# A change to a kernel

A Trainium2 kernel in raw Bass. Each change is traced through the code before it is run; then its result is given, and at the end why.

## The inputs

From the reference program:

~~~python
D_MODEL = 1024
BATCH = 1
SEQ = 512
DEPTH = 1
DEC_BATCH = 1
DEC_SEQ = 32
PAST_LEN = 1024
CHUNK = 64
N_META = 16
CONV_CH = 512
CONV_WIDTH = 31
SB_HEADS = 8
SB_HEAD_DIM = 64
SB_WIDTH = SB_HEADS * SB_HEAD_DIM
MIX_WIDTH = CONV_CH + SB_WIDTH
IN_WIDTH = 2 * CONV_CH + 3 * SB_WIDTH
Q_BLOCK = 128
N_GROUPS = 4
EXPERTS_PER_GROUP = 8
N_EXPERTS = N_GROUPS * EXPERTS_PER_GROUP
TOP_K = 2
D_EXPERT = 256
EPS = 1e-6
kernel_name = 'hymba_conformer_stickbreak_hmoe_stream'
_drawn_inputs = setup_inputs
def setup_inputs(seed: int = 0) -> dict:
    key = jax.random.key(seed)
    ks = jax.random.split(key, 24)
    f32 = jnp.float32
    nrm = lambda k, shape, s: jax.random.normal(k, shape, f32) * s
    return {
        'x_prompt': nrm(ks[0], (BATCH, SEQ, D_MODEL), 1.0),
        'x_sample': nrm(ks[1], (DEC_BATCH, DEC_SEQ, D_MODEL), 1.0),
        'cache_k': nrm(ks[2], (DEPTH, DEC_BATCH, PAST_LEN, SB_HEADS, SB_HEAD_DIM), 1.0),
        'cache_v': nrm(ks[3], (DEPTH, DEC_BATCH, PAST_LEN, SB_HEADS, SB_HEAD_DIM), 1.0),
        'cache_conv': nrm(ks[4], (DEPTH, DEC_BATCH, CONV_WIDTH - 1, CONV_CH), 0.5),
        'meta_tokens': nrm(ks[5], (N_META, D_MODEL), 1.0),
        'g_mix': 1.0 + nrm(ks[6], (DEPTH, D_MODEL), 0.02),
        'w_in': nrm(ks[7], (DEPTH, D_MODEL, IN_WIDTH), D_MODEL ** -0.5),
        'conv_w': nrm(ks[8], (DEPTH, CONV_WIDTH, CONV_CH), CONV_WIDTH ** -0.5),
        'conv_b': nrm(ks[9], (DEPTH, CONV_CH), 0.02),
        'conv_ln_g': 1.0 + nrm(ks[10], (DEPTH, CONV_CH), 0.02),
        'conv_ln_b': nrm(ks[11], (DEPTH, CONV_CH), 0.02),
        'g_sb': 1.0 + nrm(ks[12], (DEPTH, SB_WIDTH), 0.02),
        'w_out': nrm(ks[13], (DEPTH, MIX_WIDTH, D_MODEL), MIX_WIDTH ** -0.5),
        'g_ffn': 1.0 + nrm(ks[14], (DEPTH, D_MODEL), 0.02),
        'w_router_group': nrm(ks[15], (DEPTH, D_MODEL, N_GROUPS), D_MODEL ** -0.5),
        'b_router_group': nrm(ks[16], (DEPTH, N_GROUPS), 0.01),
        'w_router_expert': nrm(ks[17], (DEPTH, D_MODEL, N_EXPERTS), D_MODEL ** -0.5),
        'b_router_expert': nrm(ks[18], (DEPTH, N_EXPERTS), 0.01),
        'w_expert_in': nrm(ks[19], (DEPTH, N_EXPERTS, D_MODEL, 2 * D_EXPERT), D_MODEL ** -0.5),
        'w_expert_out': nrm(ks[20], (DEPTH, N_EXPERTS, D_EXPERT, D_MODEL), D_EXPERT ** -0.5),
        'g_final': 1.0 + nrm(ks[21], (D_MODEL,), 0.02),
    }
def setup_inputs(seed=0):
    import zlib
    import numpy as np
    out = dict(_drawn_inputs(seed))
    spreads = {}
    factors = {'conv_ln_b': 3.663,
     'g_ffn': 2.726,
     'b_router_group': 8.0,
     'b_router_expert': 4.091,
     'g_final': 2.749}
    for name, (base, spread) in spreads.items():
        noise = np.random.default_rng([zlib.crc32(name.encode()), seed]).standard_normal(out[name].shape)
        drawn = base * np.exp(spread * noise) if base else spread * noise
        out[name] = __import__('jax').numpy.asarray(drawn.astype(out[name].dtype))
    for name, factor in factors.items():
        out[name] = (out[name] * factor).astype(out[name].dtype)
    return out
~~~

## The kernel

This version passes the check below. Parts that the changes do not touch are left out, as marked.

~~~python
from contextlib import ExitStack
import concourse.bass as bass
from concourse import mybir
ALU = mybir.AluOpType
ACT = mybir.ActivationFunctionType
AX = mybir.AxisListType
F32 = mybir.dt.float32
F32R = mybir.dt.float32r
BF16 = mybir.dt.bfloat16
I32 = mybir.dt.int32
U32 = mybir.dt.uint32
P = 128
D = 1024
KD = D // P
CC = 512
NI = CC // P
HEADS, HD = 8, 64
META, SEQ, TS, PAST = 16, 512, 32, 1024
TP = META + SEQ
S0 = TP + 16
COLS = S0 + TS
HALF = COLS // 2
DENSE = TP + TS
PROJ = DENSE // 2
ROWS = [P, P, P, P, COLS - 4 * P]
NC = len(ROWS)
TAPS = 31
HIST = TAPS - 1
UW = HIST + TP + HIST + TS
US = HIST + TP
EPS = 1e-6
# ... lines 32 to 36 left out
PAIRS = NE // 2
RING = 3
WI_SLOTS, WO_SLOTS, ROW_BUFS = 7, 7, 1
HALVED = 2
# ... lines 41 to 49 stand in the diff
MORE_TURNED, MORE_XT, MORE_GU, MORE_SIL, MORE_ACT, MORE_ACT_TURNED, MORE_ACT_T, MORE_ROWS, MORE_SCALED = range(1, 10)
MORE = MORE_SCALED
def build(nc, x_prompt, x_sample, cache_k, cache_v, cache_conv, meta, g_mix, w_in, conv_w, conv_b,
          ln_g, ln_b, g_sb, w_out, g_ffn, w_rg, b_rg, w_re, b_re, w_ei, w_eo, g_fin,
          y_p, y_s, nk_p, nv_p, ncv_p, nk_s, nv_s, ncv_s):
    with ExitStack() as ctx:
        def sb(name, shape, dt=F32):
            return ctx.enter_context(nc.sbuf_tensor(name, shape, dt))
        def sem(name):
            return ctx.enter_context(nc.semaphore(name))
        ps = ctx.enter_context(nc.psum_tensor("ps", [P, 8, 512], F32))
# ... lines 61 to 70 left out
        lowf = low[:, :]
# ... lines 72 to 77 left out
        ident = sb("ident", [P, P])
        negs = sb("negs", [P, 2 * P])
        nones = negs[:, P:2 * P]
# ... lines 81 to 84 left out
        vt = sb("vt", [P, 24])
        cwt = sb("cwt", [P, NI, TAPS])
# ... lines 87 to 92 stand in the diff
        qt = qk[:, 0:NI, :]
        kt = qk[:, NI:2 * NI, :]
        h2t = [lowf[:, 4608 + 1024 * b:5632 + 1024 * b].rearrange("p (k t) -> p k t", k=KD) for b in range(2)]
# ... lines 96 to 98 left out
        def part(lo, n):
            return big[:, lo:lo + n]
        win = [part(s * 1024, 1024).rearrange("p (k n) -> p k n", k=KD) for s in range(WSLOTS)]
        wv = part(6144, 4096).rearrange("p (k n) -> p k n", k=KD)
# ... lines 103 to 109 stand in the diff
        ht_lo = low_r[:, 0:4608].rearrange("p (k t) -> p k t", k=KD)
        w_lo = [big_r[:, 1024 * s:1024 * s + 1024].rearrange("p (k n) -> p k n", k=KD) for s in range(WSLOTS)]
# ... lines 112 to 133 stand in the diff
        ko = [lowf[:, 1024 * b:1024 * b + 1024].rearrange("p (c n) -> p c n", c=2) for b in range(2)]
        ko.append(ko[0][:, 0:1, :])
# ... lines 136 to 233 left out
        dve_chain = sem("dve_chain")
        var_ready = sem("var_ready")
        rstd_ready = sem("rstd_ready")
# ... lines 237 to 248 left out
        u_done = sem("u_done")
        qk_done = sem("qk_done")
# ... lines 251 to 256 stand in the diff
        norm_ready = sem("norm_ready")
        ck_turned = sem("ck_turned")
# ... lines 259 to 265 stand in the diff
        left_ready = sem("left_ready")
        w_ready = sem("w_ready")
        w_turned = sem("w_turned")
        wtt_ready = sem("wtt_ready")
        av_done = sem("av_done")
        osq_ready = sem("osq_ready")
        onorm_ready = sem("onorm_ready")
        o_turned = sem("o_turned")
        mixa_ready = sem("mixa_ready")
# ... lines 275 to 281 stand in the diff
        res_done = sem("res_done")
# ... lines 283 to 325 left out
        y_cleared = sem("y_cleared")
        y_loaded = [sem(f"y_loaded{c}") for c in range(NC)]
        gfn_loaded = sem("gfn_loaded")
        sum_ready = sem("sum_ready")
# ... lines 330 to 337 stand in the diff
            return [dict(qb=qb, i=i, n=P * qb + P, lo=512 - P * qb - P) for i in range(NI)]
        def few(unit, q0, p0, keys):
            sts = [dict(few=unit, q0=q0, p0=p0, own=True, n=32, lo=keys, src=kt, k0=q0)]
            for k0 in range(keys - 512, -1, -512):
                sts.append(dict(few=unit, q0=q0, p0=p0, own=False, n=512, lo=k0, src=ckt if unit == 0 else kt, k0=k0))
# ... lines 343 to 349 stand in the diff
        for s, st in enumerate(steps):
            st["s"] = s
        for q, st in enumerate(order):
            st["q"], st["bank"] = q, 2 * ((NQ - 1 - q) % 2)
# ... lines 354 to 364 stand in the diff
            return order[q] if 0 <= q < NQ and "n" in order[q] else None
        def group_at(q):
            return group_end.index(q) if q in group_end else None
# ... lines 368 to 374 stand in the diff
        def each_further_tile(eng, tile, before=lambda: None):
# ... lines 376 to 389 left out
        def _(sp):
# ... lines 391 to 434 left out
            sp.dma_start(nv_p[0, 0, 512:TP].rearrange("t h d -> t (h d)"), v[0:16, 4, :]).then_inc(small_stored, 16)
# ... lines 436 to 445 stand in the diff
                    store_ko(c, ko[b][:, c % 2, :])
            store_kos(0)
            sp.wait_ge(av_done, groups[1][-1]["s"] + 1)
# ... lines 449 to 451 left out
            def load_router():
                sp.wait_ge(av_done, NS)
# ... lines 454 to 462 left out
            def load_wi(e):
                if e >= WI_SLOTS:
                    sp.wait_ge(gu_done, (e - WI_SLOTS) // 2 + 1)
                rows = w_ei[0, e].rearrange("(p k) n -> p k n", p=P)
                if e % WI_SLOTS == 5:
                    for ks, dst in wi5:
                        sp.dma_start(dst, rows[:, ks]).then_inc(wi_loaded[5], 16)
                else:
                    sp.dma_start(wi[e % WI_SLOTS], rows).then_inc(wi_loaded[e % WI_SLOTS], 16)
            def load_one_wo(e):
                if e >= WO_SLOTS:
                    sp.wait_ge(y_done, (e - WO_SLOTS) // 2 + 1)
                sp.dma_start(wo[e % WO_SLOTS], w_eo[0, e].rearrange("(p k) n -> p k n", p=P)).then_inc(wo_loaded[e % WO_SLOTS], 16)
# ... lines 476 to 501 stand in the diff
            sp.wait_ge(h2_stored[1], 16 * 2)
# ... lines 503 to 558 left out
        def _(pool):
# ... lines 560 to 584 left out
            roots = [0]
            def root(t):
                roots[0] += 1
                pool.wait_ge(var_ready, roots[0])
                pool.tensor_tensor(t, t, nhalf[0:t.shape[0], :].broadcast_to(list(t.shape)), ALU.pow).then_inc(rstd_ready, 1)
            for c in range(NC):
# ... lines 591 to 615 stand in the diff
# ... lines 616 to 703 left out
        def _(pe):
# ... lines 705 to 767 left out
            def product(j, half, k, w, h, first, last):
                cols = slice(PROJ * half, PROJ * half + PROJ)
                return pe.matmul(ps[:, proj_bank(j) + half, 0:PROJ], w[:, k, :], h[:, k, cols], start=first, stop=last,
                                 skip_group_check=True)
# ... lines 772 to 803 left out
            def turn_ck(n):
                if n < 2:
                    pe.wait_ge(qk_done, 7 + n)
                else:
                    pe.wait_ge(ckt_ready[n % 2], 1)
                for a in range(2):
                    b = 7 - 2 * n - a
                    for i in range(NI):
                        mm = pe.transpose(ps[:, 4 + 2 * (n % 2) + a, P * i:P * i + P], ckraw[:, b, P * i:P * i + P], ident[:, :])
                mm.then_inc(ck_turned, 1)
            def bank_free(q):
                if q < 2:
                    pe.wait_ge(qk_done, 5 + order[q]["bank"] // 2)
# ... lines 817 to 825 stand in the diff
                if "qb" in st:
                    i, q0 = st["i"], P * st["qb"]
# ... lines 828 to 830 left out
                    for a in range(2):
                        mm = pe.matmul(ps[:, bank + a, n - P:n], identb[:, :], later[:, :], start=False, stop=True,
                                       skip_group_check=True)
# ... lines 834 to 893 left out
            def turn_out(g):
                pe.wait_ge(onorm_ready, g + 1)
                if g == 1:
                    for unit in range(2):
                        mm = pe.transpose(ps[:, O_BANK[g], P * unit:P * unit + P], ot[:, P * unit:P * unit + P], ident[:, :])
                else:
                    for i in range(NI):
                        mm = pe.transpose(ps[:, O_BANK[g], P * i:P * i + P], osb[g % 2][:, P * i:P * i + P], ident[:, :])
                mm.then_inc(o_turned, 1)
            def turn_ko(st):
                bank_free(st["q"])
                for c in ((0, 1), (2, 3), (4,))[st["ko"]]:
                    w = ROWS[c]
# ... lines 907 to 930 stand in the diff
                    mm.then_inc(co_turned, 1)
            LATE = (4, 5, 6, 7, 0, 1, 2, 3)
            def project(c, ks, ns=(0, 1)):
                w = ROWS[c]
                def ready(k):
                    if k < NI and c == 0:
                        pe.wait_ge(mixa_ready, k + 1)
# ... lines 938 to 947 left out
                for n in ns:
                    for k in ks:
                        if n == ns[0]:
                            ready(k)
                        mm = pe.matmul(ps[0:w, OUT_BANK[c] + n, :], mixt[:, k, P * c:P * c + w],
                                       wout[:, k, 512 * n:512 * n + 512], start=k == LATE[0], stop=k == LATE[-1],
                                       skip_group_check=True)
# ... lines 955 to 957 left out
            for q in range(NQ + SUM_LAG):
# ... lines 959 to 966 stand in the diff
                    turn_ck(1)
                elif q in (2, 3):
                    turn_ck(q)
                if step_at(q - TURN_LAG):
# ... lines 971 to 992 stand in the diff
# ... lines 993 to 1053 left out
            def busy(n):
# ... lines 1055 to 1068 stand in the diff
            positions(0)
            project(3, LATE, (1,))
# ... lines 1071 to 1215 left out
        def _(act):
# ... lines 1217 to 1284 left out
            def copy_ck(n):
                b = 6 - 2 * n
                act.wait_ge(ck_turned, n + 1)
                for a in range(2):
# ... lines 1289 to 1305 stand in the diff
                if s >= 2:
# ... lines 1307 to 1309 left out
                act.copy(wtt[s % 2][r, :, 0:n], ps[r, 4:6, 0:n]).then_inc(wtt_ready, 1)
            def copy_ko(st):
                b, bank = st["ko"], st["bank"]
                act.wait_ge(ko_turned, b + 1)
# ... lines 1314 to 1366 stand in the diff
# ... lines 1367 to 1369 left out
                if c < NC - 1:
                    act.copy(h2t[c % 2][:, :, 0:w], turned[:, :, 0:w]).then_inc(h2t_ready, 1)
                    return
                act.copy(h2t[c % 2][:, 0:KD // 2, 0:w], turned[:, 0:KD // 2, 0:w]).then_inc(h2t_ready, 1)
# ... lines 1374 to 1437 left out
        def _(dve):
            chain = [0]
            rooted = [0]
            def halves(t):
                return t.rearrange("p (a t) -> p a t", a=2)
            def link(ins):
                chain[0] += 1
                ins.then_inc(dve_chain, 1)
                dve.wait_ge(dve_chain, chain[0])
# ... lines 1447 to 1512 left out
            high_part(4)
# ... lines 1514 to 1541 stand in the diff
            dve.wait_ge(small_ready, 3)
            lower(3)
            early = list(TAPS_EARLY)
            for i in range(NI):
# ... lines 1546 to 1548 left out
                dve.tensor_tensor(u[:, i, HIST:HIST + PROJ], ps[:, b, 0:PROJ], sg[:, 0:PROJ], ALU.mult).then_inc(conv_done, 1)
                dve.tensor_tensor(u[:, i, HIST + PROJ:HIST + TP], ps[:, b + 1, 0:TP - PROJ], sg[:, PROJ:TP], ALU.mult).then_inc(conv_done, 1)
                dve.tensor_tensor(u[:, i, UW - TS:UW], ps[:, b + 1, TP - PROJ:PROJ], sg[:, TP:DENSE], ALU.mult).then_inc(u_done, 1)
                lower(2 * i + 4)
# ... lines 1553 to 1605 stand in the diff
                    for unit in range(2):
                        lo = 512 + 32 * (1 - unit)
                        ins = dve.tensor_tensor(mixt[:, NI:2 * NI, lo:lo + 32],
                                                ps[:, O_BANK[g], P * unit:P * unit + P].rearrange("p (i t) -> p i t", i=NI),
                                                vt[:, 20:24].unsqueeze(2).broadcast_to([P, NI, 32]), ALU.mult)
                else:
                    c = CHUNK_OF[g]
                    ins = dve.tensor_tensor(mixt[:, NI:2 * NI, P * c:P * c + P],
                                            ps[:, O_BANK[g], :].rearrange("p (i t) -> p i t", i=NI),
                                            vt[:, 20:24].unsqueeze(2).broadcast_to([P, NI, P]), ALU.mult)
                ins.then_inc(mixb_ready, 1)
            def copy_co(b):
                dve.wait_ge(co_turned, b + 1)
                dve.tensor_copy(co[b][0:HIST, :], ps[0:HIST, b, :]).then_inc(co_ready, 1)
            def copy_ck(n):
                b = 6 - 2 * n
                dve.wait_ge(ck_turned, n + 1)
                for a in range(2):
# ... lines 1624 to 1652 stand in the diff
                return t.unsqueeze(2).broadcast_to([P, NC, n])
# ... lines 1654 to 1897 left out
def kernel(**inputs):
# ... lines 1899 to 1904 left out
    for name in _INS:
        a = _np.ascontiguousarray(inputs[name])
        arrays[f"in_{name}"] = a
        args.append(nc.dram_tensor(f"in_{name}", a.shape, _mybir.dt.from_np(a.dtype), kind="ExternalInput").ap())
    for i, shape in enumerate(_OUTS):
        args.append(nc.dram_tensor(f"out_{i}", shape, _mybir.dt.float32, kind="ExternalOutput").ap())
# ... lines 1911 to 1913 left out
~~~

## The check

Each version is built for the chip and then run in the instruction-level simulator with its race detector on. The run must end, and the outputs must be finite and agree with the reference within bounds. A version can fail by a data race, a semaphore race, a deadlock, NaN or inf, wrong values, a read of memory that it has not written, or a refusal by the build. The simulator fills memory that was never written with NaN and refuses most reads of bytes that still belong to an earlier tile. The race detector takes semaphore waits and drains, with what follows from them, as order. Queue order serves between TensorE's matmuls and transposes, except in the row-tile case below; on another engine it does not order a compute instruction's write after an earlier compute instruction's read, whatever the distance. It also counts as data races, when nothing orders them, two engines on one PSUM bank and 32-partition quadrant, reads included; two matmuls from different row tiles of one tiling mode into one bank and quadrant; and two Pool instructions in which different Q7 cores both read or both write the same 16 partitions, the cores being counted from each operand's start partition. A wait on an engine's compute instruction covers its earlier compute instructions. Most reads of SBUF or PSUM bytes last written under another tensor's name are refused, padding included.

## Change 1, to the kernel above

~~~diff
--- before.py
+++ after.py
@@ -41,9 +41,11 @@
 TAPS_EARLY = (10, 13, 13, 9, 9, 9, 9, 9, 13)
 WV_PARTS = 4
 ROUNDED_AT = {1: 1, 2: 2, 0: 3, 3: 4, 4: 5}
-TAPS_STEP = (1,) * 30
-TURN_LAG, SUM_LAG, OUT_LAG = 3, 4, 5
-MEANS_LAG, ROOT_LAG, NORM_LAG, IN_LAG = 6, 7, 8, 9
+STEP_TAPS = 4
+POOL_TAPS = (8, 10, 7)
+PRODUCTS = (1, 1, 1, 1, 2, 1, 1, 2, 1, 1, 2, 2, 1, 2, 1, 2, 1, 1, 1, 1)
+TURN_LAG, SUM_LAG = 2, 3
+SQUARE_LAG, MEANS_LAG, NORM_LAG, OUT_LAG = 4, 4, 6, 7
 WSLOTS = 6
 WARM = 12
 HSLOTS = 3
@@ -87,6 +89,8 @@
         stat = sb("stat", [P, 48])
         stat_o = sb("stat_o", [P, 4])[:, :]
         stat_h = sb("stat_h", [P, HEADS])[:, :]
+        ln_stat = stat[:, 0:NC]
+        carry = stat[:, 5:7]
         nhalf = sb("nhalf", [P, 1])
         bias36 = sb("bias36", [P, NG + NE])
         mixt = ht
@@ -103,7 +107,8 @@
         wv_lo = low_r[:, 4608:8704].rearrange("p (k n) -> p k n", k=KD)
         wv_hi = big_r[:, 10240:14336].rearrange("p (k n) -> p k n", k=KD)
         ckraw = part(10240, 4096).rearrange("p (b c) -> p b c", b=8)
-        conv = part(14336, 4 * (UW - HIST)).rearrange("p (i t) -> p i t", i=NI)
+        CW = UW - HIST
+        conv = part(14336, 4 * CW).rearrange("p (i t) -> p i t", i=NI)
         yc = part(16704, NI * COLS).rearrange("p (i t) -> p i t", i=NI)
         ht_hi = cw_r[:, 0:4608].rearrange("p (k t) -> p k t", k=KD)
         w_hi = [cw_r[:, 4608 + 1024 * s:5632 + 1024 * s].rearrange("p (k n) -> p k n", k=KD) for s in range(HSLOTS)]
@@ -112,22 +117,14 @@
         h1 = [part(21568 + 1024 * b, 1024) for b in range(2)]
         sgm = [part(23616, COLS), part(6144, COLS)]
         vecrow = part(24192, P)
-        lnsq = lowf[:, 0:NI * COLS].rearrange("p (i t) -> p i t", i=NI)
-        lnv = part(12288, COLS)
-        lnt = part(12864, COLS)
-        lnr = part(13440, COLS)
+        lnsq = part(19008, NI * COLS).rearrange("p (i t) -> p i t", i=NI)
         convrow = part(15360, CC)
         histrow = part(15872, CC)
         sq1 = part(14336, D)
         def two(lo):
             return part(lo, 1024).rearrange("p (a t) -> p a t", a=2)
-        keep = [two(1024 * b) for b in range(3)]
         wts = [two(3072 + 1024 * b) for b in range(4)]
         wtt = [two(7168 + 1024 * b) for b in range(2)]
-        def behind(lo, n):
-            return part(lo, 2 * (n + 1)).rearrange("p (a t) -> p a t", a=2)
-        left = [behind(19008 + 1026 * b, 512) for b in range(3)]
-        left_few = [behind(22086, PAST + 32), behind(10240, 512 + 32)]
         osb = [part(9216 + 512 * b, 512) for b in range(2)]
         osq = part(11330, 512)
         ot = part(24200, 256)
@@ -251,6 +248,7 @@
         conv_done = sem("conv_done")
         yc_ready = sem("yc_ready")
         mean_done = sem("mean_done")
+        spread_done = sem("spread_done")
         dev_ready = sem("dev_ready")
         devsq_ready = sem("devsq_ready")
         var_done = sem("var_done")
@@ -259,7 +257,11 @@
         ckt_ready = [sem(f"ckt_ready{r}") for r in range(2)]
         v_done = sem("v_done")
         v_ready = sem("v_ready")
-        ones_ready = sem("ones_ready")
+        tap_done = sem("tap_done")
+        head_mean_ready = sem("head_mean_ready")
+        product_ready = sem("product_ready")
+        pool_tap_done = sem("pool_tap_done")
+        carry_ready = sem("carry_ready")
         z_ready = sem("z_ready")
         keep_ready = sem("keep_ready")
         beta_ready = sem("beta_ready")
@@ -275,7 +277,7 @@
         mixb_ready = sem("mixb_ready")
         ko_turned = sem("ko_turned")
         ko_ready = sem("ko_ready")
-        ko_stored = sem("ko_stored")
+        ko_stored = [sem(f"ko_stored{b}") for b in range(3)]
         co_turned = sem("co_turned")
         co_ready = sem("co_ready")
         small_stored = sem("small_stored")
@@ -330,8 +332,7 @@
         ssq3_ready = sem("ssq3_ready")
         yo_ready = sem("yo_ready")
         yo_stored = sem("yo_stored")
-        lnr_done = sem("lnr_done")
-        lnv_ready = sem("lnv_ready")
+        last_ready = sem("last_ready")
         N_CONST = 14
         EARLY_CONST = 9
         def many(qb):
@@ -343,7 +344,9 @@
             return sts
         groups = [many(0), few(1, 512, 0, 512) + few(0, S0, 32, PAST), many(1), many(2), many(3)]
         CHUNK_OF = (0, 4, 1, 2, 3)
-        order = groups[0] + [dict(ko=0)] + groups[1] + [dict(ko=1)] + groups[2] + [dict(ko=2)] + groups[3] + groups[4]
+        ln_mean, ln_var, ln_spread = dict(ln="mean"), dict(ln="variance"), dict(ln="spread")
+        order = groups[0] + [dict(ko=0)] + groups[1] + [dict(ko=1)] + groups[2] + [dict(ko=2)] + groups[3]
+        order += [ln_mean] + groups[4][0:2] + [ln_var, groups[4][2], ln_spread, groups[4][3]]
         NQ = len(order)
         steps = [st for st in order if "n" in st]
         NS = len(steps)
@@ -354,11 +357,6 @@
         for g, sts in enumerate(groups):
             for n, st in enumerate(sts):
                 st.update(g=g, first=n == 0, last=n == len(sts) - 1)
-        whole = [st for st in steps if "qb" in st]
-        for m, st in enumerate(whole):
-            st.update(left=left[m % 3], before=whole[m - 3] if m >= 3 else None)
-        for st in groups[1]:
-            st["left"] = left_few[st["few"]]
         group_end = [sts[-1]["q"] for sts in groups]
         O_BANK = (6, 7, 6, 7, 6)
         def step_at(q):
@@ -368,7 +366,21 @@
         def mixed(c):
             return CHUNK_OF.index(c) + 1
         OUT_BANK = (2, 4, 6, 2, 6)
+        def tap_order():
+            left, last, units = [TAPS] * NI, None, NI
+            turns = [n for i in range(NI) for n in [i + 1] * TAPS_EARLY[i]]
+            for n in range(NI * TAPS):
+                units = turns[n] if n < len(turns) else NI
+                others = [i for i in range(units) if left[i] and i != last]
+                last = max(others, key=lambda i: left[i]) if others else last
+                yield last, TAPS - left[last]
+                left[last] -= 1
+        taps = list(tap_order())
+        taps_by_dve = sum(TAPS_EARLY) + STEP_TAPS
+        product_of = lambda n: part(592 * (n % 4), CW)
+        tap_before = {n: taps.index((i, j - 1)) for n, (i, j) in enumerate(taps) if j}
         proj_bank = lambda j: 2 * (j % 4)
+        LN_ROOT = NC + 3 + 1
         block = ctx.enter_context(nc.Block())
         def by_partition(t, k):
             return t.rearrange("p (q k) -> p k q", k=k)
@@ -436,10 +448,10 @@
             sp.dma_start(nv_s[0, 0].rearrange("t h d -> t (h d)"), v[32:64, 4, :]).then_inc(small_stored, 16)
             def store_ko(c, t):
                 if c < 4:
-                    sp.dma_start(nk_p[0, 0, P * c:P * c + P].rearrange("t h d -> t (h d)"), t).then_inc(ko_stored, 16)
+                    sp.dma_start(nk_p[0, 0, P * c:P * c + P].rearrange("t h d -> t (h d)"), t).then_inc(ko_stored[c // 2], 16)
                 else:
-                    sp.dma_start(nk_p[0, 0, 512:TP].rearrange("t h d -> t (h d)"), t[0:16, :]).then_inc(ko_stored, 16)
-                    sp.dma_start(nk_s[0, 0].rearrange("t h d -> t (h d)"), t[32:64, :]).then_inc(ko_stored, 16)
+                    sp.dma_start(nk_p[0, 0, 512:TP].rearrange("t h d -> t (h d)"), t[0:16, :]).then_inc(ko_stored[2], 16)
+                    sp.dma_start(nk_s[0, 0].rearrange("t h d -> t (h d)"), t[32:64, :]).then_inc(ko_stored[2], 16)
             def store_kos(b):
                 sp.wait_ge(ko_ready, b + 1)
                 for c in ((0, 1), (2, 3), (4,))[b]:
@@ -476,26 +488,25 @@
             def load_wo(g):
                 for e in (2 * g, 2 * g + 1):
                     load_one_wo(e)
+            sp.wait_ge(mixa_ready, NI)
+            load_wi(0)
             load_router()
+            load_wi(1)
             load_wi(2)
             sp.wait_ge(mixb_ready, NC)
             load_wi(3)
             load_wo(1)
             load_one_wo(5)
             store_small()
-            sp.wait_ge(mixa_ready, NI)
+            load_one_wo(0)
             sp.wait_ge(small_stored, 16 * 8)
-            load_wi(0)
+            load_one_wo(1)
             for c in range(NC):
                 if c == 4:
                     sp.wait_ge(res_done, NC)
                     load_wi(4)
                 sp.wait_ge(h2_ready, c + 1)
                 sp.dma_start(h2_dram[P * c:P * c + ROWS[c], :], h2[c % 2][0:ROWS[c], :]).then_inc(h2_stored[c % 2], 16)
-                if c == 1:
-                    load_wi(1)
-                elif c == 2:
-                    load_wo(0)
             load_wi(6)
             sp.wait_ge(logit_done, NC)
             sp.wait_ge(h2_stored[0], 16 * 3)
@@ -591,25 +602,38 @@
                 root(stat[0:ROWS[c], 24 + c:25 + c])
             pool.wait_ge(v_done, NC)
             pool.memset(zrows, 0.0).then_inc(pool_chain, 1)
-            pool.wait_ge(u_done, NI)
-            for t in left:
-                pool.memset(t[:, :, 512:513], 1.0).then_inc(ones_ready, 1)
-            pool.memset(left_few[0][:, :, PAST + 32:PAST + 33], 1.0).then_inc(ones_ready, 1)
-            pool.wait_ge(ck_turned, 4)
-            pool.memset(left_few[1][:, :, 512 + 32:512 + 33], 1.0).then_inc(ones_ready, 1)
-            def weights(st):
-                s, lo, n = st["s"], st["lo"], st["n"]
-                w = wts[s % 4][:, :, 0:n]
-                pool.wait_ge(beta_ready, s + 1)
-                pool.wait_ge(left_ready, 2 * s + 2)
-                pool.tensor_tensor(w, w, st["left"][:, :, lo + 1:lo + n + 1], ALU.mult).then_inc(w_ready, 1)
-            pool.wait_ge(ones_ready, 5)
-            for q in range(NQ + ROOT_LAG):
-                g = group_at(q - ROOT_LAG)
-                if g is not None:
-                    root(stat_o if g == 1 else stat_h)
-                if step_at(q):
-                    weights(step_at(q))
+            def tap(n):
+                i, j = taps[n]
+                last = tap_before[n]
+                if last < taps_by_dve:
+                    pool.wait_ge(tap_done, last + 1)
+                else:
+                    pool.wait_ge(pool_tap_done, last - taps_by_dve + 1)
+                t = product_of(n)
+                pool.wait_ge(product_ready, n - taps_by_dve + 1)
+                if j < TAPS - 1:
+                    pool.tensor_tensor(conv[:, i, :], t, conv[:, i, :], ALU.add).then_inc(pool_tap_done, 1)
+                    return
+                pool.tensor_tensor(yc[:, i, 0:TP], t[:, 0:TP], conv[:, i, 0:TP], ALU.add).then_inc(yc_ready, 1)
+                pool.tensor_tensor(yc[:, i, S0:COLS], t[:, US:US + TS], conv[:, i, US:US + TS], ALU.add).then_inc(pool_tap_done, 1)
+            def head_root(g):
+                t = stat_o if g == 1 else stat_h
+                roots[0] += 1
+                pool.wait_ge(var_ready, roots[0])
+                pool.tensor_scalar(t, t, EPS, None, ALU.add).then_inc(head_mean_ready, 1)
+                pool.wait_ge(head_mean_ready, g + 1)
+                pool.tensor_tensor(t, t, nhalf[:, :].broadcast_to(list(t.shape)), ALU.pow).then_inc(rstd_ready, 1)
+            marks = [taps_by_dve]
+            for n in POOL_TAPS:
+                marks.append(marks[-1] + n)
+            marks.append(NI * TAPS)
+            for g in range(3):
+                for n in range(marks[g], marks[g + 1]):
+                    tap(n)
+                head_root(g)
+            root(ln_stat)
+            head_root(3)
+            head_root(4)
             pool.wait_ge(res_done, 1)
             def iota(out, pattern, base=0, by_partition=0):
                 pool.iota(out, pattern, base=base, channel_multiplier=by_partition,
@@ -817,9 +841,15 @@
                     return
                 gone = order[q - 2]
                 if "n" in gone:
-                    pe.wait_ge(beta_ready, gone["s"] + 1)
+                    pe.wait_ge(w_ready, gone["s"] + 1)
+                elif "ko" in gone:
+                    pe.wait_ge(ko_ready, gone["ko"] + 1)
+                elif gone is ln_mean:
+                    pe.wait_ge(dev_ready, NI)
+                elif gone is ln_var:
+                    pe.wait_ge(var_ready, LN_ROOT)
                 else:
-                    pe.wait_ge(ko_ready, gone["ko"] + 1)
+                    pe.wait_ge(norm_ready, 2)
             def scores(st):
                 bank_free(st["q"])
                 bank, n = st["bank"], st["n"]
@@ -907,24 +937,34 @@
                     for i in range(NI):
                         mm = pe.transpose(ps[0:w, st["bank"] + c % 2, P * i:P * i + P], kt[:, i, P * c:P * c + w], ident[:, :])
                 mm.then_inc(ko_turned, 1)
-            def mean():
-                pe.wait_ge(beta_ready, NS)
-                pe.wait_ge(yc_ready, 2 * NI)
+            def mean(st):
+                bank_free(st["q"])
+                pe.wait_ge(yc_ready, NI)
+                pe.wait_ge(pool_tap_done, NI * TAPS - taps_by_dve)
                 for i in range(NI):
                     for half in range(2):
-                        mm = pe.matmul(ps[:, half, 0:HALF], nones[:, :], yc[:, i, HALF * half:HALF * half + HALF],
+                        mm = pe.matmul(ps[:, st["bank"] + half, 0:HALF], nones[:, :], yc[:, i, HALF * half:HALF * half + HALF],
                                        start=i == 0, stop=i == NI - 1, skip_group_check=True)
                 mm.then_inc(mean_done, 1)
-            def variance():
-                pe.wait_ge(dev_ready, NI)
+            def variance(st):
+                bank_free(st["q"])
                 for i in range(NI):
                     pe.wait_ge(devsq_ready, i + 1)
-                    for half in range(2):
-                        mm = pe.matmul(ps[:, half, 0:HALF], nones[:, :], lnsq[:, i, HALF * half:HALF * half + HALF],
-                                       start=i == 0, stop=i == NI - 1, skip_group_check=True)
+                    for c in range(NC):
+                        lo = min(P * c, COLS - P)
+                        mm = pe.matmul(ps[:, st["bank"], c:c + 1], lnsq[:, i, lo:lo + P], nones[:, 0:1],
+                                       start=i == 0 and c == 0, stop=i == NI - 1, skip_group_check=True)
                 mm.then_inc(var_done, 1)
+            def spread(st):
+                bank_free(st["q"])
+                pe.wait_ge(rstd_ready, LN_ROOT)
+                for c in range(NC):
+                    w = ROWS[c]
+                    mm = pe.matmul(ps[:, st["bank"] + c // 4, P * (c % 4):P * (c % 4) + w], ln_stat[:, c:c + 1].broadcast_to([P, P]),
+                                   ident[:, P - w:P], start=c % 4 == 0, stop=True, skip_group_check=True)
+                mm.then_inc(spread_done, 1)
             def turn_co():
-                pe.wait_ge(lnv_ready, 1)
+                pe.wait_ge(w_ready, NS)
                 for b, lo in enumerate((US - HIST, US + TS)):
                     for i in range(NI):
                         mm = pe.transpose(ps[0:HIST, b, P * i:P * i + P], u[:, i, lo:lo + HIST], ident[:, :])
@@ -959,8 +999,14 @@
                 if q < NQ:
                     if step_at(q):
                         scores(step_at(q))
+                    elif "ko" in order[q]:
+                        turn_ko(order[q])
+                    elif order[q] is ln_mean:
+                        mean(order[q])
+                    elif order[q] is ln_var:
+                        variance(order[q])
                     else:
-                        turn_ko(order[q])
+                        spread(order[q])
                 if q == 1:
                     pe.wait_ge(ck_loaded, 16)
                     turn_ck(0)
@@ -971,22 +1017,20 @@
                     turn_weights(step_at(q - TURN_LAG))
                 if step_at(q - SUM_LAG):
                     weigh(step_at(q - SUM_LAG))
-                if group_at(q - IN_LAG) is not None:
-                    turn_out(group_at(q - IN_LAG))
+                if group_at(q - OUT_LAG) is not None:
+                    turn_out(group_at(q - OUT_LAG))
                 if q == NQ:
-                    pe.wait_ge(beta_ready, NS - 1)
+                    pe.wait_ge(norm_ready, 2)
                     pe.wait_ge(wout_loaded, 16)
-                    project(0, LATE[0:4])
+                    project(0, LATE[0:4], (0,))
+                elif q == NQ + 1:
+                    project(0, LATE[0:4], (1,))
+            project(0, LATE[4:])
             for g in range(len(groups)):
-                if group_end[g] + IN_LAG >= NQ + SUM_LAG:
-                    if g == len(groups) - 1:
-                        pe.wait_ge(wtt_ready, NS)
-                        project(1, LATE[0:4])
+                if group_end[g] + OUT_LAG >= NQ + SUM_LAG:
                     turn_out(g)
-            pe.wait_ge(mixb_ready, NC)
-            project(2, LATE[0:4])
-            mean()
-            variance()
+            pe.wait_ge(wtt_ready, NS)
+            project(1, LATE[0:4])
             def turn_h2(c):
                 w = ROWS[c]
                 pe.wait_ge(h2_ready, c + 1)
@@ -1055,14 +1099,13 @@
                 for _ in range(n):
                     pe.matmul(ps[:, 2, 0:P], ident[:, :], ident[:, :], start=True, stop=True)
             turn_co()
-            project(0, LATE[4:])
             project(1, LATE[4:])
             turn_h2(0)
-            project(2, LATE[4:], (0,))
+            project(2, LATE, (0,))
             pe.wait_ge(x2_ready, 2)
             logits(0)
             turn_h2(1)
-            project(2, LATE[4:], (1,))
+            project(2, LATE, (1,))
             logits(1)
             project(3, LATE, (0,))
             turn_h2(2)
@@ -1289,17 +1332,21 @@
                     ins = act.copy(ckt[:, :, P * b + P - P * a:P * b + 2 * P - P * a],
                                    ps[:, 4 + a, :].rearrange("p (i t) -> p i t", i=NI))
                 ins.then_inc(ckt_ready[0], 1)
-            def keeps(st):
-                s, n = st["s"], st["n"]
+            def shares(st):
+                s, n, bank = st["s"], st["n"], st["bank"]
                 act.wait_ge(z_ready, s + 1)
-                if s >= 3:
-                    act.wait_ge(left_ready, 2 * s - 4)
-                act.activation(keep[s % 3][:, :, 0:n], ps[:, st["bank"]:st["bank"] + 2, 0:n], ACT.Sigmoid, scale=-1.0).then_inc(keep_ready, 1)
-            def betas(st):
-                s, n = st["s"], st["n"]
                 if s >= 4:
                     act.wait_ge(w_turned, s - 3)
-                act.activation(wts[s % 4][:, :, 0:n], ps[:, st["bank"]:st["bank"] + 2, 0:n], ACT.Sigmoid).then_inc(beta_ready, 1)
+                t = wts[s % 4][:, :, 0:n]
+                if n < 384:
+                    z = ps[:, bank:bank + 2, 0:n]
+                    act.activation(t, z, ACT.Sigmoid).then_inc(beta_ready, 2)
+                    act.activation(z, z, ACT.Sigmoid, scale=-1.0).then_inc(keep_ready, 2)
+                    return
+                for a in range(2):
+                    z = ps[:, bank + a, 0:n]
+                    act.activation(t[:, a], z, ACT.Sigmoid).then_inc(beta_ready, 1)
+                    act.activation(z, z, ACT.Sigmoid, scale=-1.0).then_inc(keep_ready, 1)
             def copy_weights(st):
                 s, n = st["s"], st["n"]
                 act.wait_ge(w_turned, s + 1)
@@ -1314,53 +1361,49 @@
                 if b < 2:
                     act.copy(ko[b], ps[:, bank:bank + 2, :]).then_inc(ko_ready, 1)
                     return
-                act.wait_ge(ko_stored, 16 * 4)
+                act.wait_ge(ko_stored[0], 16 * 2)
                 w = ROWS[4]
                 act.copy(ko[2][0:w, 0, :], ps[0:w, bank, :]).then_inc(ko_ready, 1)
-            def outputs(g):
+            def output_squares(g):
                 act.wait_ge(av_done, groups[g][-1]["s"] + 1)
-                if g == 0:
-                    act.wait_ge(y_cleared, 16 * 9)
-                if g >= 2:
-                    act.wait_ge(o_turned, g - 1)
                 if g >= 1:
                     act.wait_ge(onorm_ready, g)
                 n = 256 if g == 1 else 512
-                act.copy(ot if g == 1 else osb[g % 2], ps[:, O_BANK[g], 0:n])
-                act.square(osq[:, 0:n], ps[:, O_BANK[g], 0:n]).then_inc(osq_ready, 1)
-            def ln_roots():
-                act.wait_ge(lnv_ready, 1)
-                act.activation(lnr, lnv, ACT.Ln).then_inc(lnr_done, 1)
-                act.wait_ge(lnr_done, 1)
-                act.activation(lnr, lnr, ACT.Exp, scale=-0.5).then_inc(lnr_done, 1)
-                act.wait_ge(lnr_done, 2)
-                act.square(lnt, lnr).then_inc(lnr_done, 1)
+                act.activation(osq[:, 0:n], ps[:, O_BANK[g], 0:n], ACT.Square, scale=HD ** -0.5).then_inc(osq_ready, 1)
             def deviation_square(i):
                 act.wait_ge(dev_ready, i + 1)
-                if i == 0:
-                    act.wait_ge(ko_stored, 16 * 6)
                 act.square(lnsq[:, i, :], yc[:, i, :]).then_inc(devsq_ready, 1)
+            products = list(range(taps_by_dve, NI * TAPS))
+            def product(n):
+                i, j = taps[n]
+                if n - taps_by_dve >= 4:
+                    act.wait_ge(pool_tap_done, n - taps_by_dve - 3)
+                act.activation(product_of(n), u[:, i, j:j + CW], ACT.Copy, scale=cwt[:, i, j:j + 1]).then_inc(product_ready, 1)
             for q in range(NQ + TURN_LAG):
-                if group_at(q - OUT_LAG) is not None:
-                    outputs(group_at(q - OUT_LAG))
+                if group_at(q - SQUARE_LAG) is not None:
+                    output_squares(group_at(q - SQUARE_LAG))
                 if step_at(q):
-                    keeps(step_at(q))
+                    shares(step_at(q))
                     if q in (0, 1):
                         copy_ck(2 * q)
-                    betas(step_at(q))
-                elif q < NQ:
+                elif q < NQ and "ko" in order[q]:
                     copy_ko(order[q])
+                for _ in range(PRODUCTS[q] if q < len(PRODUCTS) else 0):
+                    product(products.pop(0))
+                if q < NQ and q and order[q - 1] is ln_mean:
+                    for i in range(NI):
+                        deviation_square(i)
+                if q == NQ:
+                    act.wait_ge(ko_stored[1], 16 * 2)
+                    act.wait_ge(ko_stored[2], 16 * 2)
+                    act.wait_ge(norm_ready, 2)
+                    for i in range(NI):
+                        act.activation(mixt[:, i, :], yc[:, i, :], ACT.Silu, bias=vt[:, 16 + i:17 + i],
+                                       scale=vt[:, 12 + i:13 + i]).then_inc(mixa_ready, 1)
                 if step_at(q - TURN_LAG):
                     copy_weights(step_at(q - TURN_LAG))
-            outputs(NC - 1)
-            act.preload_act_table_set("natural_log_exp_and_others")
-            for i in range(NI):
-                deviation_square(i)
-            ln_roots()
-            for i in range(NI):
-                act.wait_ge(norm_ready, i + 1)
-                act.activation(mixt[:, i, :], yc[:, i, :], ACT.Silu, bias=vt[:, 16 + i:17 + i],
-                               scale=vt[:, 12 + i:13 + i]).then_inc(mixa_ready, 1)
+            assert not products
+            output_squares(NC - 1)
             def copy_h2t(c):
                 w = ROWS[c]
                 turned = ps[:, 0:2, :].rearrange("p b (k t) -> p (b k) t", t=P)
@@ -1514,28 +1557,18 @@
             def lower(j):
                 dve.wait_ge(w_hi_ready, WV_PARTS + j + 1)
                 dve.tensor_tensor(w_lo[j % WSLOTS], win[j % WSLOTS], w_hi[j % HSLOTS].bitcast(F32), ALU.subtract).then_inc(w_lo_ready, 1)
-            CW = UW - HIST
-            taps_left, tapped, last_tap = [TAPS] * NI, [0] * NI, [None]
-            def tap(units):
-                others = [i for i in range(units) if taps_left[i] and i != last_tap[0]]
-                if not others and not taps_left[last_tap[0] or 0]:
-                    return
-                i = max(others, key=lambda i: taps_left[i]) if others else last_tap[0] or 0
-                j = TAPS - taps_left[i]
+            tapped = [0]
+            def tap():
+                n = tapped[0]
+                i, j = taps[n]
                 if j == 0:
-                    ins = dve.tensor_scalar(conv[:, i, :], u[:, i, 0:CW], cwt[:, i, 0:1], None, ALU.mult)
+                    ins = dve.tensor_scalar(conv[:, i, :], u[:, i, 0:CW], cwt[:, i, 0:1], vt[:, 8 + i:9 + i], ALU.mult, ALU.add)
                 else:
-                    dve.wait_ge(dve_chain, tapped[i])
+                    dve.wait_ge(tap_done, tap_before[n] + 1)
                     ins = dve.scalar_tensor_tensor(conv[:, i, :], u[:, i, j:j + CW], cwt[:, i, j:j + 1],
                                                    conv[:, i, :], ALU.mult, ALU.add)
-                chain[0] += 1
-                ins.then_inc(dve_chain, 1)
-                tapped[i], last_tap[0] = chain[0], i
-                taps_left[i] -= 1
-                if j == TAPS - 1:
-                    dve.wait_ge(dve_chain, tapped[i])
-                    for dst, src in ((yc[:, i, 0:TP], conv[:, i, 0:TP]), (yc[:, i, S0:COLS], conv[:, i, US:US + TS])):
-                        dve.tensor_scalar(dst, src, vt[:, 8 + i:9 + i], None, ALU.add).then_inc(yc_ready, 1)
+                ins.then_inc(tap_done, 1)
+                tapped[0] += 1
             for j in range(HSLOTS):
                 lower(j)
             low_part(4)
@@ -1553,53 +1586,63 @@
                 dve.wait_ge(conv_done, 2 * i + 2)
                 dve.wait_ge(u_done, i + 1)
                 for _ in range(early.pop(0)):
-                    tap(i + 1)
+                    tap()
                 lower(2 * i + 5)
             for j in range(12, 16):
                 for _ in range(early.pop(0)):
-                    tap(NI)
+                    tap()
                 lower(j)
             for _ in range(early.pop(0)):
-                tap(NI)
-            def deviation(i):
-                if i == 0:
-                    dve.wait_ge(mean_done, 1)
-                    dve.wait_ge(yc_ready, 2 * NI)
-                dve.scalar_tensor_tensor(halves(yc[:, i, :]), ps[:, 0:2, 0:HALF], 1.0 / CC,
-                                         halves(yc[:, i, :]), ALU.mult, ALU.add).then_inc(dev_ready, 1)
-            def variances():
+                tap()
+            def deviations(st):
+                dve.wait_ge(mean_done, 1)
+                for i in range(NI):
+                    dve.scalar_tensor_tensor(halves(yc[:, i, :]), ps[:, st["bank"]:st["bank"] + 2, 0:HALF], 1.0 / CC,
+                                             halves(yc[:, i, :]), ALU.mult, ALU.add).then_inc(dev_ready, 1)
+            def variances(st):
                 dve.wait_ge(var_done, 1)
-                dve.tensor_scalar(halves(lnv), ps[:, 0:2, 0:HALF], -1.0 / CC, EPS, ALU.mult, ALU.add).then_inc(lnv_ready, 1)
-            def refine():
-                dve.wait_ge(lnr_done, 3)
-                dve.wait_ge(lnv_ready, 1)
-                link(dve.scalar_tensor_tensor(lnt, lnt, -0.5, lnv, ALU.mult, ALU.mult))
-                link(dve.scalar_tensor_tensor(lnr, lnt, 1.5, lnr, ALU.add, ALU.mult))
-                dve.wait_ge(dev_ready, NI)
-            def normed(i):
-                dve.tensor_tensor(yc[:, i, :], yc[:, i, :], lnr, ALU.mult).then_inc(norm_ready, 1)
-            def running_products(st):
-                s, n, lo, t = st["s"], st["n"], st["lo"], st["left"]
-                dve.wait_ge(keep_ready, s + 1)
-                if "few" in st and not st["own"]:
-                    dve.wait_ge(left_ready, 2 * s)
-                elif st.get("before"):
-                    dve.wait_ge(w_ready, st["before"]["s"] + 1)
+                dve.tensor_scalar(ln_stat, ps[:, st["bank"], 0:NC], -1.0 / CC, EPS, ALU.mult, ALU.add).then_inc(var_ready, 1)
+            def normed(st):
+                dve.wait_ge(spread_done, 1)
+                dve.wait_ge(devsq_ready, NI)
+                for lo, n, bank in ((0, 512, st["bank"]), (512, COLS - 512, st["bank"] + 1)):
+                    dve.tensor_tensor(yc[:, :, lo:lo + n], ps[:, bank, 0:n].unsqueeze(1).broadcast_to([P, NI, n]),
+                                      yc[:, :, lo:lo + n], ALU.mult).then_inc(norm_ready, 1)
+            def weights(st):
+                s, n, bank = st["s"], st["n"], st["bank"]
+                cached = "few" in st and not st["own"]
+                if cached:
+                    dve.wait_ge(carry_ready, carried[0])
                 for a in range(2):
-                    k = keep[s % 3][:, a, 0:n][:, ::-1]
-                    start = t[:, a, lo + n:lo + n + 1] if "few" in st and not st["own"] else 1.0
-                    dve.tensor_tensor_scan(t[:, a, lo:lo + n][:, ::-1], k, k, start, ALU.mult, ALU.min).then_inc(left_ready, 1)
+                    dve.wait_ge(keep_ready, 2 * s + a + 1)
+                    k = ps[:, bank + a, 0:n][:, ::-1]
+                    dve.tensor_tensor_scan(k, k, nones[:, 0:1].broadcast_to([P, n]), carry[:, a:a + 1] if cached else 1.0,
+                                           ALU.mult, ALU.max).then_inc(left_ready, 1)
+                w = wts[s % 4]
+                dve.wait_ge(left_ready, 2 * s + 2)
+                dve.wait_ge(beta_ready, 2 * s + 2)
+                if cached:
+                    dve.tensor_tensor(w[:, :, n - 1:n], w[:, :, n - 1:n], carry.unsqueeze(2), ALU.mult).then_inc(last_ready, 1)
+                    lasts[0] += 1
+                if "few" in st and not st["last"] and st["k0"] + n != PAST + n:
+                    if cached:
+                        dve.wait_ge(last_ready, lasts[0])
+                    dve.tensor_copy(carry.unsqueeze(2), ps[:, bank:bank + 2, 0:1]).then_inc(carry_ready, 1)
+                    carried[0] += 1
+                dve.tensor_tensor(w[:, :, 0:n - 1], ps[:, bank:bank + 2, 1:n], w[:, :, 0:n - 1], ALU.mult).then_inc(w_ready, 1)
             def head_means(g):
                 t, n = (stat_o, 256) if g == 1 else (stat_h, 512)
                 dve.wait_ge(osq_ready, g + 1)
-                link(dve.tensor_reduce(t, osq[:, 0:n].rearrange("p (h d) -> p h d", d=HD), AX.X, ALU.add))
-                dve.tensor_scalar(t, t, 1.0 / HD, EPS, ALU.mult, ALU.add).then_inc(var_ready, 1)
+                dve.tensor_reduce(t, osq[:, 0:n].rearrange("p (h d) -> p h d", d=HD), AX.X, ALU.add).then_inc(var_ready, 1)
             def heads_normed(g):
-                rooted[0] += 1
-                dve.wait_ge(rstd_ready, rooted[0])
+                dve.wait_ge(rstd_ready, NC + g + 1 + (g >= 3))
+                if g == 0:
+                    dve.wait_ge(y_cleared, 16 * 9)
+                elif g >= 2:
+                    dve.wait_ge(o_turned, g - 1)
                 t, o, n = (stat_o, ot, 4) if g == 1 else (stat_h, osb[g % 2], HEADS)
-                o = o.rearrange("p (h d) -> p h d", d=HD)
-                dve.tensor_tensor(o, o, t.unsqueeze(2).broadcast_to([P, n, HD]), ALU.mult).then_inc(onorm_ready, 1)
+                dve.tensor_tensor(o.rearrange("p (h d) -> p h d", d=HD), ps[:, O_BANK[g], 0:n * HD].rearrange("p (h d) -> p h d", d=HD),
+                                  t.unsqueeze(2).broadcast_to([P, n, HD]), ALU.mult).then_inc(onorm_ready, 1)
             def outputs_in(g):
                 dve.wait_ge(o_turned, g + 1)
                 if g == 1:
@@ -1624,29 +1667,27 @@
                     ins = dve.tensor_copy(ckt[:, :, P * b + P - P * a:P * b + 2 * P - P * a],
                                           ps[:, 6 + a, :].rearrange("p (i t) -> p i t", i=NI))
                 ins.then_inc(ckt_ready[1], 1)
-            dve.wait_ge(ones_ready, 4)
-            for q in range(NQ + IN_LAG):
+            carried, lasts = [0], [0]
+            for q in range(NQ + OUT_LAG + 1):
                 if group_at(q - NORM_LAG) is not None:
                     heads_normed(group_at(q - NORM_LAG))
                 if step_at(q):
                     if q in (0, 1):
                         copy_ck(2 * q + 1)
-                    if step_at(q).get("few") == 1 and step_at(q)["own"]:
-                        dve.wait_ge(ones_ready, 5)
-                    running_products(step_at(q))
+                    weights(step_at(q))
+                elif q < NQ and order[q] is ln_mean:
+                    deviations(order[q])
+                elif q < NQ and order[q] is ln_var:
+                    variances(order[q])
+                elif q < NQ and order[q] is ln_spread:
+                    normed(order[q])
                 if group_at(q - MEANS_LAG) is not None:
                     head_means(group_at(q - MEANS_LAG))
-                if group_at(q - IN_LAG) is not None:
-                    outputs_in(group_at(q - IN_LAG))
-                for _ in range(TAPS_STEP[q] if q < len(TAPS_STEP) else 0):
-                    tap(NI)
-            assert not any(taps_left)
-            for i in range(NI):
-                deviation(i)
-            variances()
-            refine()
-            for i in range(NI):
-                normed(i)
+                if group_at(q - OUT_LAG) is not None:
+                    outputs_in(group_at(q - OUT_LAG))
+                if tapped[0] < taps_by_dve:
+                    tap()
+            rooted[0] = NC + NC + 1
             copy_co(0)
             copy_co(1)
             def wide(t, n):
~~~

### Trace

1. The hunks in order.
 - Constants: TAPS_STEP goes. STEP_TAPS=4, POOL_TAPS, PRODUCTS and new lags come in.
 - `stat`: `ln_stat`=0:5, `carry`=5:7.
 - `conv` uses CW=590. `lnsq` moves to `part(19008)`. The `keep`, `left`, `lnv`, `lnt` and `lnr` views go.
 - Semaphores: tap_done, product_ready, pool_tap_done, carry_ready, head_mean_ready, spread_done and last_ready are new. ko_stored becomes three.
 - `order` gains three ln entries. `tap_order`, `product_of` and LN_ROOT are added.
 - SP: stores and expert loads are reordered.
 - Pool: ones and `weights` go. `tap`, `head_root` and a loop over `marks` come in.
 - PE: `bank_free`, `mean`, `variance`, `spread` and the projection order change.
 - ACT: `shares` works in place in PSUM. Products, squares and Silu move inside the q loop.
 - DVE: taps are counted by list. `weights`, deviations, variances and `normed` are inside the q loop.

2. The order. Group 0 is q0-3, ko0 is 4, group 1 is 5-9 (2+3 steps), ko1 is 10, group 2 is 11-14, ko2 is 15 and group 3 is 16-19. Then ln_mean is 20, two steps are 21-22, ln_var is 23, a step is 24, ln_spread is 25 and a step is 26. So NQ=27 and NS=21. Banks alternate 0 and 2, with q=26 on 0 and q=20 on 0.

3. Tap totals. TAPS_EARLY sums to 10+13+13+5·9+13=94. With STEP_TAPS, `taps_by_dve` is 98. The list has 4·31=124 entries, which agrees with the old 94+30. So 26 taps, n=98..123, belong to ACT and Pool. On DVE, `if tapped[0] < taps_by_dve: tap()` runs at q0-3 and stops at 98.

4. ACT products. PRODUCTS has 20 entries, six of them 2, so its sum is 26. `assert not products` holds. Product n waits `pool_tap_done >= n - 101` once four slots are in use. For n=102 that is 1, for n=110 it is 9, and for n=123 it is 22. A slot is 592 wide against CW=590, and four slots end at 2368, below `wts` at 3072. Slot reuse closes on that wait.

5. The `ko` views are in `lowf`, while products and weights are in `big`, so no clash shows there. `copy_ko` for b=2 reuses `ko[0]` after `act.wait_ge(ko_stored[0], 16 * 2)`, which is both stores of that buffer. That closes.

6. Pool taps. `marks = [taps_by_dve]` starts at 98. POOL_TAPS (8, 10, 7) appends 106, 116 and 123, then `marks.append(NI * TAPS)` appends 124. The only loop is `for g in range(3): for n in range(marks[g], marks[g + 1]): tap(n)`.
 - g=0 runs n=98..105, g=1 runs 106..115 and g=2 runs 116..122.
 - That is 8+10+7=25 taps. The interval marks[3]..marks[4], which is n=123, is in no loop. After g=2 come `root(ln_stat)`, `head_root(3)` and `head_root(4)`.
 Does any other printed line run tap 123? DVE stops at 98, and the other `tap` is Pool's alone. Nothing does.

7. What waits on it. Each Pool `tap` gives one `pool_tap_done`, from the add when j<30 or from the second yc write when j=30, so the final value is 25. `mean` has `pe.wait_ge(pool_tap_done, NI * TAPS - taps_by_dve)`, that is 26.
 The last yield exhausts the last unit, so n=123 has j=30. Its first instruction is also the fourth `yc_ready`. `pe.wait_ge(yc_ready, NI)` needs 4 and meets 3. PE halts at q=20 for two independent reasons.

8. Can an earlier item stop Pool before this? Tap 98 waits on its unit's previous tap. By then the longest-first picks rotate among units, so the previous one is a few places back: `tap_done` below 98, else `pool_tap_done`. Both are reachable. `head_root(0)` waits `var_ready` 6 after NC=5 earlier roots, which `head_means(0)` gives at q=3+4=7. Products up to n=105 are issued by ACT at q=5, and those up to 115 by q=10. No cycle appears, so Pool arrives at `root(ln_stat)`.

9. Pool then waits `var_ready` 9. This comes from `variances` at q=23, after `mean_done`, which PE never gives. DVE stops at q=20 in `dve.wait_ge(mean_done, 1)`. ACT passes q=20 without an ln call, enters q=21 and waits in `shares` for `z_ready`, which PE has not issued. SP waits on `mixa_ready`. All of them depend on PE at q=20, and nothing left can supply count 26.

10. PSUM in place. ACT issues `act.activation(t, z, ACT.Sigmoid)` and then `act.activation(z, z, ACT.Sigmoid, scale=-1.0)`. Is the write of z ordered after the first read? No wait on beta_ready stands between them, and queue order on ACT does not serve for a write after a read. The second instruction also reads the same z in place, so the detector may treat this as the update of its own operand, but no printed line orders the pair. This remains an open race possibility at q=0.

11. DVE against ACT. For n≥384, DVE scans bank a=0 after `keep_ready` 2s+1 while ACT works in bank a=1. The Trainium skill's PSUM page puts collisions per bank and quadrant, so different banks are clean. For n<384 both banks are finished before +2 arrives. That closes.

12. `carry`. At q=6 the last-column multiply reads carry. At q=7 the tensor_copy writes it after `dve.wait_ge(left_ready, 2 * s + 2)`, a wait on a later scan that covers the read. In the cached case at q=8, `last_ready` is waited before the copy. Scan starts wait `carry_ready`. That closes.

13. PSUM operands. The scan has one PSUM tensor, and its other input is `nones`, an SBUF broadcast, so the one-PSUM-input limit for VectorE holds. The final multiply in `weights` reads one PSUM and one SBUF tensor. Pool touches only SBUF. `nones` is negative (−1), and max with it leaves the positive product unchanged.

14. `bank_free` now waits `w_ready` of the step two earlier. The final DVE multiply gives it after all reads of the scores banks, so PE overwrites safely.

15. Weighing. The missing tap n=123 is certain on every schedule: 25 increments against a wait for 26, and three yc_ready against four. The ACT reuse of z is met sooner but rests on how an in-place operand is treated, so it ranks as the main alternative. The forecast is a hang at the layer-norm mean, with PE, DVE, ACT, Pool and SP all stuck.

Verdict before the run: it deadlocks (chance of passing: 2 in 100).

### Result

The version deadlocked.

~~~text
DeadlockException: Deadlock detected!
simulate(): machine quiescent with 37 timeline(s) still parked — deadlock:
  core 0 I-131: parked on SemWait { wait: SyncWait { sync_type: semaphore, id: 191, ant_name: Some("ko_ready"), wait_mode: sem_ge_imm, wait_value: Some(1), wait_reg: None }, receive_overhead_ns: 0 }
  core 0 I-1896: parked on SemWait { wait: SyncWait { sync_type: semaphore, id: 181, ant_name: Some("w_ready"), wait_mode: sem_ge_imm, wait_value: Some(2), wait_reg: None }, receive_overhead_ns: 29 }
  core 0 I-3798: parked on SemWait { wait: SyncWait { sync_type: semaphore, id: 177, ant_name: Some("z_ready"), wait_mode: sem_ge_imm, wait_value: Some(4), wait_reg: None }, receive_overhead_ns: 4 }
  core 0 I-436: parked on SemWait { wait: SyncWait { sync_type: semaphore, id: 172, ant_name: Some("tap_done"), wait_mode: sem_ge_imm, wait_value: Some(96), wait_reg: None }, receive_overhead_ns: 8 }
  core 0 I-4568: parked on SemWait { wait: SyncWait { sync_ty
~~~

## Trying a fix

The message is cut before it names what DVE waits for. PE waits for `w_ready` 2, the new `bank_free(3)`; ACT for `z_ready` 4, Pool for `tap_done` 96 and SP for `ko_ready` 1 follow. DVE gives `w_ready` 2 at q=1 only after `copy_ck(3)`, which needs `ck_turned` 4; PE issues `turn_ck(3)` after `scores` at q=3. Changing `beta_ready` to `w_ready` closed that ring. `turn_ck(3)` must precede `scores(3)`; at q=2 it does, and `copy_ck(3)` stays covered before bank 6 is reused. `TURN_LAG` 2 likely needs ACT's `copy_ck(2)` finished first, so `ckt_ready[0]` 2 is awaited. Also mended: step 6's missing tap (25 increments against 26), and step 10's unordered write of `z`.

~~~diff
--- before.py
+++ after.py
@@ -628,8 +628,9 @@
                 marks.append(marks[-1] + n)
             marks.append(NI * TAPS)
-            for g in range(3):
+            for g in range(4):
                 for n in range(marks[g], marks[g + 1]):
                     tap(n)
-                head_root(g)
+                if g < 3:
+                    head_root(g)
             root(ln_stat)
             head_root(3)
@@ -1012,6 +1013,8 @@
                     turn_ck(0)
                     turn_ck(1)
-                elif q in (2, 3):
-                    turn_ck(q)
+                elif q == 2:
+                    turn_ck(2)
+                    turn_ck(3)
+                    pe.wait_ge(ckt_ready[0], 2)
                 if step_at(q - TURN_LAG):
                     turn_weights(step_at(q - TURN_LAG))
@@ -1342,4 +1345,5 @@
                     z = ps[:, bank:bank + 2, 0:n]
                     act.activation(t, z, ACT.Sigmoid).then_inc(beta_ready, 2)
+                    act.wait_ge(beta_ready, 2 * s + 2)
                     act.activation(z, z, ACT.Sigmoid, scale=-1.0).then_inc(keep_ready, 2)
                     return
@@ -1347,4 +1351,5 @@
                     z = ps[:, bank + a, 0:n]
                     act.activation(t[:, a], z, ACT.Sigmoid).then_inc(beta_ready, 1)
+                    act.wait_ge(beta_ready, 2 * s + a + 1)
                     act.activation(z, z, ACT.Sigmoid, scale=-1.0).then_inc(keep_ready, 1)
             def copy_weights(st):
~~~

`turn_ck(3)` needs only DVE's `copy_ck(1)` from q=0, and the added PE wait needs `copy_ck(2)`, whose `ck_turned` 3 is already issued, so neither closes a new ring. Pool then runs 26 taps, giving `yc_ready` 4. ACT waits on its own finished `beta_ready`. The run never got past q=3, so the layer norm, the reordered loads and left-out waits in `turn_weights` and `weigh` remain untested. A further race there is the main risk. Chance of passing: 62 in 100.

The patched version failed with a data race.

~~~text
RaceCondition: Single-core race (core 0)
READ(low) without proper synchronization with prior op WRITE(low) which is Pool instruction #67, but this READ is only synchronized with Pool instructions through #66.
Prior Instruction I-537 :  PL Iota wait:S[res_done]>=1 out=[dt.float32@low_set+14152:[[14256, 128], [1, 32]]] pattern=[[1, 32]] base=0 channel_multiplier=0  update:S[zero_ready]++1
Current Instruction I-2529 :  PE Matmult out=[dt.float32@ps_set+384:[[4096, 30], [1, 128]]] in=[dt.float32@ident_set:[[128, 128], [1, 128]], dt.float32@low_set+14164:[[14256, 128], [1, 30]]] start_tensor_calc=True stop_tensor_calc=True is_transpose=True tile_size=(128, 32) tile_position=(0, 0)  update:S[co_turned]++1
~~~

### A second try, on top of the first

The first fault is gone: PE passes the ring and the layer norm, and a race it hid now shows. Pool's `Iota` (I-537), behind `res_done` 1, writes columns 14152 to 14183 of `low`; PE's transpose (I-2529) reads from 14164, 30 columns. Its output `ps`+384 is bank 0, i=3: `u[:, 3, 528:558]` in `turn_co`. Before the change `turn_co()` preceded `project(0, LATE[4:])`, so `res_done` 1, which likely marks that projection's end, implied the reads of `u`. The change moved the projection ahead of `turn_co`. Pool must therefore wait for the transposes themselves: `co_turned` 2, as `turn_co` gives one increment for each `b`. Waiting at Pool keeps the new projection order, and the later `res_done` count of NC comes after `turn_co` already.

~~~diff
--- before.py
+++ after.py
@@ -637,4 +637,5 @@
             head_root(4)
             pool.wait_ge(res_done, 1)
+            pool.wait_ge(co_turned, 2)
             def iota(out, pattern, base=0, by_partition=0):
                 pool.iota(out, pattern, base=base, channel_multiplier=by_partition,
~~~

`co_turned` reaches 2 once PE has run `turn_co`, which waits for `w_ready` NS and for nothing that Pool gives after its last `head_root`, so no ring arises. The wait orders every transposed read of `u` before the iotas. Bytes that the expert loads now fill earlier, `load_wi(0)` and `load_wi(1)` above all, rest on left-out views, so another race from the reordered loads is the remaining risk. Chance of passing: 72 in 100.

The patched version passed the check.

The pass confirms that the ring, the missing tap and the iota race are gone; it was not run on a chip. The patch cures them and keeps the change. The last hunk alone separates the run that raced from the run that passed; the hunks of the first try were not tested apart. The `ckt_ready[0]` wait and the meaning of `res_done` are guesses at left-out lines. No run showed that the `beta_ready` waits or the `ckt_ready[0]` wait are needed. The first run issued `turn_weights(0)` at q=2 without the latter and reported no race, so the first try was wrong to call the waits in `turn_weights` wholly untested. By the code, `weights` ahead of `copy_ck` would also break the ring.

## Why change 1 failed

The rule comes from the code: a wait never ends when its increment can only follow an instruction that stands behind the wait in its own engine's order. The old kernel had the same DVE order and was protected because `bank_free` waited on ACT's `beta_ready`. The cycle is of semaphores only, so a chip would hang too.

The race's rule, from the check: an overwrite by another engine must be ordered after the earlier reads, by semaphore waits or drains and what follows from them. The old place of `turn_co` supplied it.

The trace in hindsight. The outcome was right by a cause the run never reached. Steps 6 and 7 found the missing tap, a real later fault.
- Step 7, "PE halts at q=20": PE halts at q=3.
- Step 8, "No cycle appears": the ck_turned and w_ready cycle exists. "Both are reachable": `tap_done` 96 is not. "at q=5" is q=6 (eighth product) and "by q=10" is q=13 (eighteenth).
- Step 9, "DVE stops at q=20": q=1. ACT "enters q=21": it parks at q=3. "SP waits on `mixa_ready`": on ko_ready. "All of them depend on PE at q=20": on PE at q=3. "Pool then waits `var_ready` 9", and step 8's "Pool arrives at `root(ln_stat)`": Pool never leaves its first taps, since DVE stops at 95 taps and Pool's tap 99 follows tap 95.
- Step 15, "a hang at the layer-norm mean": the hang is at q=3.

On step 10's doubt: the patched version waits on `beta_ready` between the two sigmoids, so its pass does not test the pair without that wait. The first run got past three such pairs and reported no race.

The trace did not follow the moved `project(0, LATE[4:])` to Pool's iotas over `u`.

To carry over. When a wait moves from one engine's semaphore to another's, walk the waits that stand ahead of the new increment, here `copy_ck` ahead of `weights`, and check that none needs, directly or through another engine, an increment the waiting engine issues later. When work moves ahead of a read of bytes that are overwritten later, check which overwrite waits on that work's count alone.
